# A change to a kernel

A Trainium2 kernel in Tile for eight cores. Each change is traced through the code before it is run; then its result is given, and at the end why.

## The inputs

From the reference program:

~~~python
D_MODEL = 1024
BATCH = 1
SEQ = 1024
DEPTH = 1
HEAD_DIM = 64
HEADS_PER_GROUP = 8
DILATED_GROUPS = ((128, 1), (512, 4), (2048, 16))
N_ATTN_HEADS = HEADS_PER_GROUP * len(DILATED_GROUPS)
ATTN_QKV_WIDTH = N_ATTN_HEADS * HEAD_DIM
ATTN_OUT_WIDTH = HEADS_PER_GROUP * HEAD_DIM
N_FOURIER_GROUPS = 4
FOURIER_GROUP_DIM = 128
FOURIER_WIDTH = N_FOURIER_GROUPS * FOURIER_GROUP_DIM
D_FF = 4 * D_MODEL
NUM_BUCKETS = 32
REL_MAX_DISTANCE = 1024
Q_OFF = 0
K_OFF = Q_OFF + ATTN_QKV_WIDTH
V_OFF = K_OFF + ATTN_QKV_WIDTH
F_OFF = V_OFF + ATTN_QKV_WIDTH
GA_OFF = F_OFF + FOURIER_WIDTH
GF_OFF = GA_OFF + D_MODEL
IN_WIDTH = GF_OFF + D_MODEL
DEEPNORM_ALPHA = (2 * DEPTH) ** 0.25
DEEPNORM_BETA = (8 * DEPTH) ** -0.25
LN_EPS = 1e-5
NEG_INF = -1e30
kernel_name = "hybrid_fourier_dilated_attn_encoder"
_drawn_inputs = setup_float32
def setup_float32(seed: int = 0) -> dict:
    key = jax.random.key(0)
    ks = jax.random.split(key, 16)
    f32 = jnp.float32
    nrm = lambda k, shape, scale: jax.random.normal(k, shape, f32) * scale
    return {
        "x": nrm(ks[0], (BATCH, SEQ, D_MODEL), 1.0),
        "rel_bias": nrm(ks[1], (NUM_BUCKETS, N_ATTN_HEADS), 0.1),
        "w_in": nrm(ks[2], (DEPTH, D_MODEL, IN_WIDTH), D_MODEL ** -0.5),
        "w_fourier_out": nrm(ks[3], (DEPTH, FOURIER_WIDTH, D_MODEL), DEEPNORM_BETA * FOURIER_WIDTH ** -0.5),
        "w_attn_out": nrm(ks[4], (DEPTH, ATTN_OUT_WIDTH, D_MODEL), DEEPNORM_BETA * ATTN_OUT_WIDTH ** -0.5),
        "w_out": nrm(ks[5], (DEPTH, D_MODEL, D_MODEL), DEEPNORM_BETA * D_MODEL ** -0.5),
        "ln1_g": 1.0 + nrm(ks[6], (DEPTH, D_MODEL), 0.02),
        "ln1_b": nrm(ks[7], (DEPTH, D_MODEL), 0.02),
        "w_up": nrm(ks[8], (DEPTH, D_MODEL, D_FF), D_MODEL ** -0.5),
        "b_up": nrm(ks[9], (DEPTH, D_FF), 0.02),
        "w_down": nrm(ks[10], (DEPTH, D_FF, D_MODEL), DEEPNORM_BETA * D_FF ** -0.5),
        "b_down": nrm(ks[11], (DEPTH, D_MODEL), 0.02),
        "ln2_g": 1.0 + nrm(ks[12], (DEPTH, D_MODEL), 0.02),
        "ln2_b": nrm(ks[13], (DEPTH, D_MODEL), 0.02),
    }
def setup_float32(seed=0):
    import zlib
    import numpy as np
    out = dict(_drawn_inputs(seed))
    spreads = {}
    factors = {'rel_bias': 8.0,
     'w_attn_out': 3.436,
     'ln1_b': 2.766,
     'b_up': 4.658,
     'b_down': 3.946,
     'ln2_g': 2.889,
     'ln2_b': 2.747}
    for name, (base, spread) in spreads.items():
        noise = np.random.default_rng([zlib.crc32(name.encode()), seed]).standard_normal(out[name].shape)
        drawn = base * np.exp(spread * noise) if base else spread * noise
        out[name] = __import__('jax').numpy.asarray(drawn.astype(out[name].dtype))
    for name, factor in factors.items():
        out[name] = (out[name] * factor).astype(out[name].dtype)
    return out
def setup_inputs():
    return {k: jnp.asarray(v).astype(jnp.bfloat16) for k, v in setup_float32(0).items()}
~~~

## The kernel

This version passes the check below. Parts that the changes do not touch are left out, as marked.

~~~python
import math
import numpy as np
import ml_dtypes
import concourse.bass as bass
from concourse import mybir
from concourse.masks import make_identity
BF = mybir.dt.bfloat16
F32 = mybir.dt.float32
ACT = mybir.ActivationFunctionType
OP = mybir.AluOpType
GROUPS = [list(range(8))]
ALPHA = 2.0 ** 0.25
EPS = 1e-5
NEG = -1e30
W = 384
CORES = ("core_a", "core_b", "hbm")
def input_shard_spec():
    return {
        "w_fourier_out": (None, None, CORES),
        "w_attn_out": (None, None, CORES),
        "w_up": (None, None, CORES),
        "b_up": (None, CORES),
        "w_down": (None, CORES, None),
    }
# ... lines 25 to 30 left out
def _bias_onehot():
    oh = np.zeros((33, 6, W), np.float32)
    for g, d in enumerate((1, 4, 16)):
        for rev in range(2):
            i = np.arange(W)
            rel = (192 - i) if rev else (i - 192)
            if g < 2:
                b, ok = _buckets(rel * d), np.abs(rel) <= 64
            else:
                b, ok = _buckets(rel // 2 * d), (rel % 2 == 0) & (np.abs(rel) <= 126)
            oh[b[ok], 2 * g + rev, i[ok]] = 1.0
            oh[32, 2 * g + rev, i[~ok]] = NEG
    return oh.reshape(33, 6 * W).astype(ml_dtypes.bfloat16)
def _chan_dft():
    ch = np.arange(64)[:, None]
    t = np.zeros((8, 64, 128), np.float64)
    for c in range(8):
        j = 2 * np.arange(64)[None, :] + c % 2
        a = 2 * np.pi * ((ch * j) % 128) / 128
        t[c, :, 0:64] = np.cos(a) / math.sqrt(128)
        t[c, :, 64:128] = np.sin(a) / math.sqrt(128)
    return t.reshape(8 * 64, 128).astype(ml_dtypes.bfloat16)
def _fold_sign():
    s = np.ones((8, 128), np.float32)
    s[1::2] = -1.0
    return s.reshape(1024, 1)
def _seq_dft():
    s = np.arange(512)
    a = 2 * np.pi * ((s[:, None] * s[None, :]) % 1024) / 1024
    t = np.stack([np.cos(a) / 32, np.sin(a) / 32], 0)
    return t.reshape(1024, 512).astype(ml_dtypes.bfloat16)
def _f32_consts():
    signs = ((1, 1, 1, 1), (1, -1, 1, -1), (1, 1, -1, -1), (1, -1, -1, 1))
    c = np.zeros((4, 128, 128), np.float32)
    for j, sg in enumerate(signs):
        for b in range(4):
            for b2 in range(4):
                for t in range(32):
                    c[j, 32 * b + t, 32 * b2 + t] = sg[b] / 4
    return np.ascontiguousarray(c.transpose(1, 0, 2)).reshape(128, 512)
def _red_onehot():
    c = np.zeros((128, 2, 32), np.float32)
    for s in range(2):
        for p in range(128):
            c[p, s, 16 * s + p % 16] = 1.0
    return c.reshape(128, 64).astype(ml_dtypes.bfloat16)
def _alt():
    r = np.where(np.arange(512) % 2 == 0, 1.0, -1.0) / 32
    return r.reshape(1, 512).astype(ml_dtypes.bfloat16)
def _weave(a, b):
    n, m = len(a), len(b)
    j = 0
    for i, f in enumerate(a):
        f()
        while j < m and (j + 1) * n <= (i + 1) * m:
            b[j]()
            j += 1
    for f in b[j:]:
        f()
def kernel(tc, ins, outs):
    with tc.manual_schedule(engines={mybir.EngineType.PE, mybir.EngineType.Activation, mybir.EngineType.DVE, mybir.EngineType.Pool}):
        _kernel(tc, ins, outs)
def _kernel(tc, ins, outs):
    nc = tc.nc
    out = outs[0]
    pid = nc.sync.partition_id()
    pida = nc.scalar.partition_id()
    oh_d = nc.inline_tensor(_bias_onehot(), name="oh_d")
    cd_d = nc.inline_tensor(_chan_dft(), name="cd_d")
    sd_d = nc.inline_tensor(_seq_dft(), name="sd_d")
    fc_d = nc.inline_tensor(_f32_consts(), name="fc_d")
    ro_d = nc.inline_tensor(_red_onehot(), name="ro_d")
    al_d = nc.inline_tensor(_alt(), name="al_d")
    sg_d = nc.inline_tensor(_fold_sign(), name="sg_d")
    with (
        tc.sbuf_pool(name="sb", bufs=1) as sb,
        tc.sbuf_pool(name="wk", bufs=2) as wk,
        tc.psum_pool(name="ps", bufs=1) as ps,
        tc.tile_pool(name="dr", bufs=1, space=bass.MemoryType.DRAM) as dr,
        nc.allow_non_contiguous_dma(reason="small strided loads"),
        nc.allow_low_precision(reason="bf16 max"),
    ):
        def mm_tile(dt=F32, n=512):
            return ps.tile([128, n], dt, name="mm", tag="mm", bufs=3)
        def s_tile():
            return ps.tile([128, 512], F32, name="s", tag="s", bufs=3)
        def acc_tile():
            return ps.tile([128, 512], F32, name="acc", tag="acc", bufs=1)
        def sm_tile(shape, dt=F32):
            return ps.tile(shape, dt, name="sm", tag="sm", bufs=1)
        wz = sb.tile([128, 512], BF, name="wz")
        nc.vector.memset(wz[:], 0.0)
        def warm(n, w):
            pw = s_tile()
            for i in range(n):
                nc.tensor.matmul(pw[:, 0:w], wz[:, 0:128], wz[:, 0:w], start=True, stop=True, skip_group_check=True)
        warm(24, 128)
        w_in = ins["w_in"][0].rearrange("(k p) c -> p k c", p=128)
        tab = sb.tile([33, 3], BF, name="tab")
        nc.vector.memset(tab[32:33], 1.0)
        nc.sync.dma_start(
            out=tab[0:32],
            in_=ins["rel_bias"].rearrange("b (g h) -> b g h", h=8)[:, :, bass.ds(pid, 1)].rearrange("b g o -> b (g o)"),
        )
        xk = sb.tile([128, 8, 128], BF, name="xk")
        nc.sync.dma_start(out=xk[:], in_=ins["x"][0].rearrange("(t p) d -> p t d", p=128)[:, :, bass.ds(pid * 128, 128)])
        oh = sb.tile([33, 6 * W], BF, name="oh", tag="early2")
        nc.scalar.dma_start(out=oh[:], in_=oh_d[:, :])
        wq = sb.tile([128, 8, 3, 128], BF, name="wq", tag="wqh", bufs=2)
        wv = sb.tile([128, 8, 3, 64], BF, name="wv", tag="wqh", bufs=2)
        def head_cols(sec, g, i):
            o = 1536 * sec + 512 * g
            return w_in[:, :, o:o + 512][:, :, bass.ds(i * 64, 64)]
        for g in range(3):
            for c in range(2):
                nc.sync.dma_start(out=wq[:, :, g, 64 * c:64 * c + 64], in_=head_cols(c, g, pid))
        gb = sb.tile([128, 5, 256], BF, name="gb")
        for i, nm in enumerate(("ln1_g", "ln1_b", "b_down", "ln2_g", "ln2_b")):
            for c in range(4):
                nc.sync.dma_start(out=gb[32 * c:32 * c + 32, i, :], in_=ins[nm][0:1, 256 * c:256 * c + 256].to_broadcast([32, 256]))
        al = sb.tile([1, 512], BF, name="al")
        nc.sync.dma_start(out=al[:], in_=al_d[:, :])
        alc = sb.tile([128, 1], BF, name="alc")
        nc.sync.dma_start(out=alc[:], in_=al_d[0:1, 0:128].rearrange("o p -> p o"))
        bu16 = sb.tile([128, 4], BF, name="bu16")
        nc.sync.dma_start(out=bu16[:], in_=ins["b_up"][0].rearrange("(m p) -> p m", p=128))
        fc = sb.tile([128, 512], F32, name="fc")
        nc.sync.dma_start(out=fc[:], in_=fc_d[:, :])
        ro = sb.tile([128, 2, 32], BF, name="ro")
        nc.sync.dma_start(out=ro[:].rearrange("p s t -> p (s t)"), in_=ro_d[:, :])
        ident = sb.tile([128, 128], BF, name="ident")
        make_identity(nc, ident[:])
        xm = sb.tile([128, 1024], BF, name="xm")
        xT = sb.tile([128, 8, 1024], BF, name="xT", tag="xt")
        big = sb.tile([128, 8, 1024], BF, name="bigr", tag="big")
        mTs = [sb.tile([128, 8, 64], BF, name=f"mTall{h}") for h in range(2)]
        hTs = [sb.tile([128, 8, 512], BF, name=f"hT{h}") for h in range(2)]
        cm = tc.collective(replica_groups=GROUPS, shared_outs=[xT[:], big[:], mTs[0][:], mTs[1][:], hTs[0][:]], sems=9)
        cc = cm.__enter__()
        def send(i, dst, src, cc=cc, **kw):
            inc = cc.remote_dma_broadcast_einops(dst, src, remote_sem=cc.sems[i], **kw)
            cc.wait_inc(cc.sems[i], inc, acquire=[dst])
        ag = dict(repeat="R p f -> S p R f")
        tabr = sb.tile([33, 3, 128], BF, name="tabr")
        nc.vector.tensor_copy(tabr[:], tab[:].unsqueeze(2).to_broadcast([33, 3, 128]))
        px = mm_tile(BF, 1024)
        for t in range(8):
            nc.tensor.transpose(px[:, t * 128:(t + 1) * 128], xk[:, t, :], ident[:])
        nc.vector.tensor_copy(xm[:, 0:256], px[:, 0:256])
        nc.scalar.copy(xm[:, 256:512], px[:, 256:512])
        nc.vector.tensor_copy(xm[:, 512:1024], px[:, 512:1024])
        for i, (a, b) in enumerate(((0, 256), (256, 512), (512, 1024))):
            send(i, xT[:, :, a:b], xm[:, a:b], **ag)
        V = sb.tile([128, 3, 8, 128], BF, name="V")
        nc.gpsimd.memset(V[:, :, :, 64:128], 1.0)
        Q = sb.tile([65, 3, 1024], BF, name="Q")
        K = sb.tile([65, 3, 1024], BF, name="K")
        nc.gpsimd.memset(K[64:65], 1.0)
        mhalf = sb.tile([128, 2], F32, name="mhalf")
        nc.gpsimd.memset(mhalf[:], -0.5)
        svs = [sb.tile([128, 2, 8], F32, name=f"sv{i}") for i in range(6)]
        for sv in svs:
            nc.gpsimd.memset(sv[:], math.sqrt(EPS))
        wf = sb.tile([128, 8, 128], BF, name="wf")
        sg = sb.tile([128, 1], F32, name="sg")
        cd = sb.tile([64, 128], BF, name="cd")
        wg = sb.tile([128, 8, 2, 128], BF, name="wg")
        sd = sb.tile([128, 2, 4, 512], BF, name="sd", tag="sdd")
        wy = sb.tile([128, 8, 128], BF, name="wy")
        wo = sb.tile([128, 8, 1024], BF, name="wo")
        xr = sb.tile([128, 2, 2, 256], BF, name="xr")
        wu = sb.tile([128, 8, 512], BF, name="wu")
        wd = sb.tile([128, 4, 1024], BF, name="wd")
        def load_v():
            for g in range(3):
                nc.scalar.dma_start(out=wv[:, :, g, :], in_=head_cols(2, g, pida))
        def load_f():
            nc.scalar.dma_start(out=wf[:], in_=w_in[:, :, 4608:5120][:, :, bass.ds((pida // 2) * 128, 128)])
            nc.scalar.dma_start(out=sg[:], in_=sg_d[bass.ds(pida * 128, 128), :])
            nc.scalar.dma_start(out=cd[:], in_=cd_d[bass.ds(pida * 64, 64), :])
        def load_sd():
            for f in range(2):
                nc.scalar.dma_start(out=sd[:, f], in_=sd_d[512 * f:512 * f + 512, :].rearrange("(t p) s -> p t s", p=128))
        def load_g():
            for i in range(2):
                nc.scalar.dma_start(out=wg[:, :, i, :], in_=w_in[:, :, 5120 + 1024 * i:6144 + 1024 * i][:, :, bass.ds(pida * 128, 128)])
        def load_y():
            nc.scalar.dma_start(out=wy[0:64], in_=ins["w_attn_out"][0].rearrange("(r e) c -> e r c", e=64))
            for i in range(2):
                nc.scalar.dma_start(
                    out=wy[64:128, i:8:2, :], in_=ins["w_fourier_out"][0].rearrange("(g m p) c -> m p g c", g=4, p=2)[:, i])
        def load_x():
            for h in range(2):
                for c in range(4):
                    nc.scalar.dma_start(
                        out=xr[32 * c:32 * c + 32, h],
                        in_=ins["x"][0, 512 * h:512 * h + 512, 256 * c:256 * c + 256][bass.ds(pida * 64, 64), :].rearrange("(q t) f -> t q f", q=2))
        def load_o():
            for i in range(4):
                nc.scalar.dma_start(out=wo[:, 2 * i:2 * i + 2], in_=ins["w_out"][0, 256 * i:256 * i + 256].rearrange("(k p) c -> p k c", p=128))
        def load_mlp():
            for i in range(2):
                nc.scalar.dma_start(out=wu[:, 4 * i:4 * i + 4], in_=ins["w_up"][0, 512 * i:512 * i + 512].rearrange("(k p) c -> p k c", p=128))
            for i in range(2):
                nc.scalar.dma_start(out=wd[:, 2 * i:2 * i + 2], in_=ins["w_down"][0, 256 * i:256 * i + 256].rearrange("(k p) c -> p k c", p=128))
        vsb = sb.tile([128, 6, W], BF, name="vsb", tag="early")
        for i in range(6):
            p = mm_tile()
            nc.tensor.matmul(p[:, 0:W], tabr[:, i // 2, :], oh[:, i * W:(i + 1) * W], start=True, stop=True)
            if i % 2:
                nc.scalar.activation(vsb[:, i, :], p[:, 0:W], ACT.Copy, scale=8.0)
            else:
                nc.vector.tensor_scalar(vsb[:, i, :], p[:, 0:W], 8.0, None, OP.mult)
        vdr = dr.tile([6, 128 * W], BF, name="vdr")
        nc.scalar.dma_start(out=vdr[:].rearrange("v (p w) -> p v w", p=128), in_=vsb[:])
        toe = vdr[:, 128:128 + 128 * (W - 1)].rearrange("v (p w) -> p v w", w=W - 1)
        BT = sb.tile([128, 6, 256], BF, name="BT")
        nc.gpsimd.dma_start(out=BT[:], in_=toe[:, :, 0:256])
        warm(2, 512)
        def evac_qk(n, g, p):
            nc.scalar.copy(Q[0:64, g, n * 512:(n + 1) * 512], p[0:64, :])
            nc.vector.tensor_copy(K[0:64, g, n * 512:(n + 1) * 512], p[64:128, :])
        def proj_qk(n, g):
            p = mm_tile()
            def mm(k):
                nc.tensor.matmul(p[:], wq[:, k, g, :], xT[:, k, n * 512:(n + 1) * 512], start=k == 0, stop=k == 7)
                if k == 7:
                    evac_qk(n, g, p)
            return [lambda k=k: mm(k) for k in range(8)]
        def toks(t, g, i):
            if g == 0:
                return t[:, 128 * i:128 * i + 128]
            if g == 1:
                s = 512 * (i // 4) + i % 4
                return t[:, s:s + 509:4]
            return t[:, i:i + 1017:8]
        mall = sb.tile([128, 24], F32, name="mall")
        def first_pass(g, i, dst):
            if g == 0:
                lo, hi = max(0, 128 * i - 64), min(1024, 128 * i + 192)
                kk, b0 = K[0:64, 0, lo:hi], lo - (128 * i - 64)
                bias = BT[:, 0, b0:b0 + hi - lo]
                n = hi - lo
            elif g == 1:
                h, r = divmod(i, 4)
                kk = K[0:64, 1, r + 4 * 64 * h:r + 4 * (64 * h + 191) + 1:4]
                bias = BT[:, 2, 64 - 64 * h:256 - 64 * h]
                n = 192
            else:
                kk = toks(K[0:64, 2, :], 2, i)
                bias = BT[:, 4, 64:192]
                n = 128
            nc.tensor.matmul(dst[:, 0:n], toks(Q[0:64, g, :], g, i), kk, start=True, stop=True, skip_group_check=True)
            c = g * 8 + i
            def reduce():
                junk = wk.tile([128, 256], BF, name="junk", tag="junk")
                nc.vector.tensor_tensor_reduce(junk[:, 0:n], dst[:, 0:n], bias, 1.0, NEG, OP.add, OP.max, mall[:, c:c + 1])
            return reduce
        def first_pass_pairs(g):
            def pair(i):
                st = s_tile()
                r0 = first_pass(g, i, st[:, 0:256])
                r1 = first_pass(g, i + 1, st[:, 256:512])
                r0()
                r1()
            return [lambda i=i: pair(i) for i in range(0, 8, 2)]
        def proj_v(g):
            p = mm_tile()
            def mm(i, k):
                nc.tensor.matmul(p[:, 64 * i:64 * i + 64], toks(xT[:, k, :], g, i), wv[:, k, g, :], start=k == 0, stop=k == 7, skip_group_check=True)
                if i == 7 and k == 7:
                    nc.scalar.copy(V[:, g, :, 0:64], p[:].rearrange("p (i c) -> p i c", i=8))
            return [lambda i=i, k=k: mm(i, k) for i in range(8) for k in range(8)]
        def run(*lists):
            for l in lists:
                for f in l:
                    f()
        pq = [mm_tile() for g in range(3)]
        for i in range(2):
            for g in range(3):
                for k in range(8):
                    nc.tensor.matmul(pq[g][:, 256 * i:256 * i + 256], wq[:, k, g, :], xT[:, k, 256 * i:256 * i + 256], start=k == 0, stop=k == 7, skip_group_check=True)
                if i:
                    evac_qk(0, g, pq[g])
                    (load_v, load_f, load_sd)[g]()
        fp0, fp1, fp2 = (first_pass_pairs(g) for g in range(3))
        run(proj_qk(1, 0))
        load_y()
        _weave(proj_qk(1, 1), fp0[0:1])
        _weave(proj_qk(1, 2), fp0[1:2])
        load_g()
        v0, v1, v2 = proj_v(0), proj_v(1), proj_v(2)
        _weave(v0 + v1, fp0[2:] + fp1 + fp2)
        w64 = sb.tile([128, 8, 64], BF, name="w64")
        u_sb = sb.tile([64, 1024], BF, name="u_sb")
        load_x()
        load_o()
        def gate(h, i):
            p = mm_tile()
            for k in range(8):
                nc.tensor.matmul(p[:], wg[:, k, i, :], xT[:, k, 512 * h:512 * h + 512], start=k == 0, stop=k == 7)
            tg = sb.tile([128, 512], BF, name=f"tg{h}{i}")
            nc.scalar.activation(tg[:], p[:], ACT.Tanh, scale=0.5)
            return tg
        mneg = sb.tile([128, 24], BF, name="mneg")
        nc.vector.tensor_scalar(mneg[:], mall[:], -1.0, None, OP.mult)
        pm = sm_tile([24, 128], BF)
        nc.tensor.transpose(pm[:], mneg[:], ident[:])
        mT = sb.tile([24, 128], BF, name="mT")
        nc.vector.tensor_copy(mT[:], pm[:])
        nc.vector.scalar_tensor_tensor(w64[:], wf[:, :, 64:128], sg[:, 0:1], wf[:, :, 0:64], OP.mult, OP.add)
        mrow = sb.tile([65, 24, 128], BF, name="mrow", tag="early")
        nc.sync.dma_start(out=mrow[64:65], in_=mT[:])
        run(v2)
        pu = mm_tile()
        for k in range(8):
            for n in range(2):
                nc.tensor.matmul(pu[64 * n:64 * n + 64, :], w64[:, k, :], xT[:, k, n * 512:(n + 1) * 512], start=k == 0, stop=k == 7, skip_group_check=True)
        mr0 = mrow[64:65, 0:8, :].rearrange("o a b -> o (a b)")
        mr1 = mrow[64:65, 8:16, :].rearrange("o (h r) p -> o h p r", h=2)
        mr2 = mrow[64:65, 16:24, :].rearrange("o r n -> o n r")
        mt = sb.tile([65, 1024], BF, name="mt", tag="early2")
        def union_max(h):
            sl = slice(512 * h, 512 * h + 512)
            nc.vector.tensor_tensor(
                mt[64:65, sl].rearrange("o (p r) -> o p r", r=4), mr0[:, sl].rearrange("o (p r) -> o p r", r=4), mr1[:, h], OP.min)
            nc.vector.tensor_tensor(
                Q[64:65, 0, sl].rearrange("o (n r) -> o n r", r=8), mt[64:65, sl].rearrange("o (n r) -> o n r", r=8), mr2[:, 64 * h:64 * h + 64, :], OP.min)
            nc.scalar.copy(Q[64:65, 1, sl], Q[64:65, 0, sl])
            nc.vector.tensor_copy(Q[64:65, 2, sl], Q[64:65, 0, sl])
# ... lines 361 to 364 left out
        ue = sb.tile([64, 512], BF, name="ue")
        uo = sb.tile([64, 512], BF, name="uo")
        nc.gpsimd.memset(uo[:, 0:1], 0.0)
        nc.gpsimd.tensor_copy(ue[:, 0:1], u_sb[:, 0:1])
        nc.vector.tensor_tensor(ue[:, 1:512], u_sb[:, 1:512], u_sb[:, 1023:512:-1], OP.add)
        nc.vector.tensor_tensor(uo[:, 1:512], u_sb[:, 1:512], u_sb[:, 1023:512:-1], OP.subtract)
        load_mlp()
        aF = sb.tile([128, 1024], BF, name="aF")
        zc = sb.tile([128, 4, 64], BF, name="zc")
        zs = sb.tile([128, 4, 64], BF, name="zs")
        zn = sb.tile([128, 4, 64], BF, name="zn")
        z1 = sb.tile([1, 64], BF, name="z1")
# ... lines 377 to 404 left out
        def regions(h):
            r = []
            for j in range(8):
                lo, hi = max(512 * h, 128 * j - 64), min(512 * h + 512, 128 * j + 192)
                if lo < hi:
                    b0 = lo - (128 * j - 64)
                    r.append((0, j, hi - lo, BT[:, 1, b0:b0 + hi - lo], (lo, 1)))
            for rr in range(4):
                for kt in range(2):
                    lo, hi = max(128 * h, 128 * kt - 64), min(128 * h + 128, 128 * kt + 192)
                    b0 = lo - (128 * kt - 64)
                    r.append((1, kt * 4 + rr, hi - lo, BT[:, 3, b0:b0 + hi - lo], (rr + 4 * lo, 4)))
            for i in range(8):
                r.append((2, i, 64, BT[:, 5, 64 + 64 * h:128 + 64 * h], (512 * h + i, 8)))
            return r
        def view(t, start, step, n):
            return t[:, start:start + step * (n - 1) + 1:step] if step > 1 else t[:, start:start + n]
        def pack(regs):
            banks, cur, used = [], [], 0
            for r in regs:
                if used + r[2] > 512 or (cur and cur[0][0][0] != r[0]):
                    banks.append((cur, used))
                    cur, used = [], 0
                cur.append((r, used))
                used += r[2]
            banks.append((cur, used))
            return banks
        def second_pass(h):
            nc.scalar.preload_act_table_set("natural_log_exp_and_others")
            acc = acc_tile()
            banks = pack(regions(h))
            pts = []
            def scores(bi):
                regs, used = banks[bi]
                st = s_tile()
                for (g, kt, n, bias, (s0, sp)), o in regs:
                    nc.tensor.matmul(st[:, o:o + n], ident[:], bias, start=True, stop=False, skip_group_check=True)
                    nc.tensor.matmul(st[:, o:o + n], toks(K[0:65, g, :], g, kt), view(Q[0:65, g, :], s0, sp, n), start=False, stop=True, skip_group_check=True)
                pt = wk.tile([128, 512], BF, name="pt", tag="pt", bufs=3)
                nc.scalar.activation(pt[:, 0:used], st[:, 0:used], ACT.Exp, scale=0.125)
                pts.append(pt)
            def values(bi):
                regs, used = banks[bi]
                for ri, ((g, kt, n, bias, (s0, sp)), o) in enumerate(regs):
                    nc.tensor.matmul(
                        view(acc[:], s0 - 512 * h, sp, n), V[:, g, kt, :], pts[bi][:, o:o + n],
                        start=bi == 0 and ri == 0, stop=bi == len(banks) - 1 and ri == len(regs) - 1, skip_group_check=True)
            nb = len(banks)
            def step(b):
                if b < nb:
                    scores(b)
                if b >= 2:
                    values(b - 2)
            def divide():
                rec = wk.tile([64, 512], F32, name="rec", tag="rec", bufs=1)
                nc.scalar.activation(rec[:], acc[64:128, :], ACT.Ln)
                nc.scalar.activation(rec[:], rec[:], ACT.Exp, scale=-1.0)
                nc.vector.tensor_tensor(aF[0:64, 512 * h:512 * h + 512], acc[0:64, :], rec[:], OP.mult)
            return [lambda b=b: step(b) for b in range(nb + 2)], divide
        def merge(h):
            ya, yf = mm_tile(), mm_tile()
            c = slice(512 * h, 512 * h + 512)
            for r in range(8):
                nc.tensor.matmul(ya[:], wy[0:64, r, :], big[0:64, r, c], start=r == 0, stop=r == 7)
                nc.tensor.matmul(yf[:], wy[64:128, r, :], big[64:128, r, c], start=r == 0, stop=r == 7)
            m1 = wk.tile([128, 512], BF, name="m1", tag="m1", bufs=1)
            m2 = wk.tile([128, 512], BF, name="m2", tag="m2", bufs=1)
            mg = sb.tile([128, 512], BF, name=f"mg{h}")
            nc.vector.scalar_tensor_tensor(m1[:], tgs[h, 0][:], 1.0, ya[:], OP.add, OP.mult)
            nc.vector.scalar_tensor_tensor(m2[:], tgs[h, 1][:], 1.0, yf[:], OP.add, OP.mult)
            nc.vector.tensor_tensor(mg[:], m1[:], m2[:], OP.add)
            return mg
        def ln_a(r, nq):
            st6 = wk.tile([128, 2, 6], F32, name="st6", tag="st6")
            mv = wk.tile([128, 2, 2], F32, name="mv", tag="mv")
            for q in range(nq):
                nc.vector.bn_stats(st6[:, q, :], r[:, q, :])
            for q in range(nq):
                nc.vector.bn_aggr(mv[:, q, :], st6[:, q, :])
            return mv
        def ln_b(mv, nq):
            pst = sm_tile([128, 2, 8])
            nc.tensor.matmul(pst[:, 0:nq, 0:2], fc[:, 0:128], mv[:, 0:nq, :], start=True, stop=True, skip_group_check=True)
            for j in range(3):
                nc.tensor.matmul(pst[:, 0:nq, 2 + j], fc[:, 128 * (j + 1):128 * (j + 2)], mv[:, 0:nq, 0], start=True, stop=True, skip_group_check=True)
            return pst
        def ln_c(r, nq, gi, dst, sv, pst):
            nc.vector.tensor_copy(sv[:, 0:nq, 0:5], pst[:, 0:nq, 0:5])
            vv = wk.tile([128, 2], F32, name="vv", tag="vv")
            jk = wk.tile([128, 4], F32, name="jk", tag="jk")
            for q in range(nq):
                nc.vector.tensor_tensor_reduce(jk[:], sv[:, q, 2:6], sv[:, q, 2:6], 1.0, sv[:, q, 1:2], OP.mult, OP.add, vv[:, q:q + 1])
            rstd = wk.tile([128, 2], F32, name="rstd", tag="rstd")
            nc.gpsimd.tensor_tensor(rstd[:, 0:nq], vv[:, 0:nq], mhalf[:, 0:nq], OP.pow)
            t = wk.tile([128, 2, 256], F32, name="lnt", tag="lnt", bufs=1)
            for q in range(nq):
                nc.vector.scalar_tensor_tensor(t[:, q, :], r[:, q, :], sv[:, q, 0:1], gb[:, gi, :], OP.subtract, OP.mult)
            for q in range(nq):
                nc.vector.scalar_tensor_tensor(dst[:, q, :], t[:, q, :], rstd[:, q:q + 1], gb[:, gi + 1, :], OP.mult, OP.add)
        hss = [sb.tile([128, 2, 256], BF, name=f"hs{h}") for h in range(2)]
        hls = [sb.tile([128, 8, 64], BF, name=f"hl{h}") for h in range(2)]
        hbs = [sb.tile([128, 2, 256], F32, name=f"hb{h}") for h in range(2)]
        def out_proj(h):
# ... lines 508 to 514 left out
            r1 = wk.tile([128, 2, 256], F32, name="r1", tag="r1")
# ... lines 516 to 530 left out
        def residual2(h):
            for q in range(2):
                nc.vector.scalar_tensor_tensor(hbs[h][:, q, :], hss[h][:, q, :], ALPHA, gb[:, 2, :], OP.mult, OP.add)
# ... lines 534 to 543 left out
        bu = sb.tile([128, 4], F32, name="bu")
        nc.gpsimd.tensor_copy(bu[:], bu16[:])
        xa = sb.tile([128, 2, 512], F32, name="xa")
        nc.gpsimd.tensor_scalar(xa[:], xr[:].rearrange("p h q f -> p h (q f)"), ALPHA, 0.0, OP.mult, OP.add)
        tgs[0, 0] = gate(0, 0)
        tgs[0, 1] = gate(0, 1)
        mg = merge(0)
        send(5, mTs[0][:], mg[:].rearrange("p (s t) -> p s t", s=8), **a2a)
        steps, divide = second_pass(1)
        half = (len(steps) + 1) // 2
        run(steps[0:half])
        r1 = out_proj(0)
        mv = ln_a(r1, 2)
        run(steps[half:])
        divide()
        send(7, big[0:64, :, 512:1024], aF[0:64, 512:1024], **ag)
        pst = ln_b(mv, 2)
# ... lines 561 to 569 left out
        e_all = sb.tile([128, 8, 1024], BF, name="e_all", tag="xt")
        oa = sb.tile([128, 4, 8, 256], BF, name="oa", tag="big")
        dd = sb.tile([128, 4, 1024], BF, name="dd", tag="sdd")
        os_ = sb.tile([128, 4, 256], BF, name="os_")
        h1s = [sb.tile([128, 4, 512], BF, name=f"h1{h}", tag="wqh", bufs=2) for h in range(2)]
        def mlp_up(h, m):
            p = mm_tile()
            for k in range(8):
                nc.tensor.matmul(p[:].rearrange("p (r t) -> p r t", r=8), wu[:, k, m * 128:(m + 1) * 128], hTs[h][:, :, k * 64:(k + 1) * 64], start=k == 0, stop=k == 7)
            a = wk.tile([128, 512], BF, name="a", tag="a")
            nc.scalar.activation(a[:].rearrange("p (s r t) -> p r s t", s=4, r=8), p[:].rearrange("p (r s t) -> p r s t", r=8, s=4), ACT.Relu, bias=bu[:, m:m + 1])
            nc.vector.tensor_tensor(h1s[h][:, m, :], a[:], a[:], OP.mult)
        def mlp_down(cc, h, s, hook=None):
            d = dd[:, s, :]
            for c in range(2):
                p = mm_tile()
                for m in range(4):
                    nc.tensor.matmul(p[:], h1s[h][:, m, 128 * s:128 * s + 128], wd[:, m, 512 * c:512 * c + 512], start=m == 0, stop=m == 3)
                if hook and not c:
                    hook()
                if c:
                    nc.vector.tensor_copy(d[:, 512:1024], p[:])
                else:
                    nc.scalar.copy(d[:, 0:512], p[:])
            i = 4 * h + s
            inc = cc.remote_dma_broadcast_einops(e_all[:, i, :], d, remote_sem=cc.sems[i], rearrange="R (S t) f -> S (R t) f", sizes={"t": 16})
            cc.wait_inc(cc.sems[i], inc, acquire=[e_all[:, i, :]])
        def reduce(pr, h, s):
            for c in range(4):
                nc.tensor.matmul(
                    pr[32 * c:32 * c + 32, 0:256], ro[:, s % 2, :], e_all[:, 4 * h + s, 256 * c:256 * c + 256],
                    start=s % 2 == 0, stop=s % 2 == 1, skip_group_check=True)
        def fin_a(h, q, pr):
            r2 = wk.tile([128, 1, 256], F32, name="r2", tag="r2")
            nc.vector.tensor_tensor(r2[:, 0, :], pr[:, 0:256], hbs[h][:, q, :], OP.add)
            return r2, ln_a(r2, 1)
        def fin_c(cc, h, q, r2, pst):
            i = 2 * h + q
            ln_c(r2, 1, 3, os_[:, i:i + 1, :], svs[2 + i], pst)
            send(8 + i, oa[:, i], os_[:, i, :], cc=cc, **ag)
            for c in range(4):
                o = out[0, 512 * h:512 * h + 512, 256 * c:256 * c + 256].rearrange("(r q t) f -> q t r f", r=8, q=2)
                (nc.scalar if c % 2 and i == 3 else nc.sync).dma_start(out=o[q], in_=oa[32 * c:32 * c + 32, i])
        mlp_up(0, 0)
        r1 = out_proj(1)
        mv = ln_a(r1, 2)
        mlp_up(0, 1)
        pst = ln_b(mv, 2)
# ... lines 618 to 620 left out
        with tc.collective(replica_groups=GROUPS, shared_outs=[e_all[:], oa[:], hTs[1][:]], sems=13, stream="mlp") as cc:
# ... lines 622 to 646 left out
            mlp_down(cc, 1, 2)
            pr = s_tile()
            reduce(pr, 1, 0)
            reduce(pr, 1, 1)
            r2, mv = fin_a(1, 0, pr)
            pst = []
            mlp_down(cc, 1, 3, lambda: pst.append(ln_b(mv, 1)))
            fin_c(cc, 1, 0, r2, pst[0])
            pr = s_tile()
            reduce(pr, 1, 2)
            reduce(pr, 1, 3)
            r2, mv = fin_a(1, 1, pr)
            pst = ln_b(mv, 1)
            fin_c(cc, 1, 1, r2, pst)
~~~

## The check

Each version is built for the chip and then run in the instruction-level simulator with its race detector on. The run must end, and the outputs must be finite and agree with the reference within bounds. A version can fail by a data race, a semaphore race, a deadlock, NaN or inf, wrong values, a read of memory that it has not written, or a refusal by the build. The simulator fills memory that was never written with NaN and refuses most reads of bytes that still belong to an earlier tile. Tile gives a tile its slot at its first write; tiles of one tag take their slots in the order in which the code first writes them, while other ready work may be reordered; a deadlock over slots is found when the kernel is built.

## Change 1, to the kernel above

~~~diff
--- before.py
+++ after.py
@@ -60,14 +60,15 @@
     t = np.stack([np.cos(a) / 32, np.sin(a) / 32], 0)
     return t.reshape(1024, 512).astype(ml_dtypes.bfloat16)
 def _f32_consts():
-    signs = ((1, 1, 1, 1), (1, -1, 1, -1), (1, 1, -1, -1), (1, -1, -1, 1))
-    c = np.zeros((4, 128, 128), np.float32)
-    for j, sg in enumerate(signs):
-        for b in range(4):
-            for b2 in range(4):
-                for t in range(32):
-                    c[j, 32 * b + t, 32 * b2 + t] = sg[b] / 4
-    return np.ascontiguousarray(c.transpose(1, 0, 2)).reshape(128, 512)
+    c = np.zeros((128, 131), np.float32)
+    for b in range(4):
+        for b2 in range(4):
+            for t in range(32):
+                c[32 * b + t, 32 * b2 + t] = 0.25
+    for j, sg in enumerate(((1, -1, 1, -1), (1, 1, -1, -1), (1, -1, -1, 1))):
+        for p in range(128):
+            c[p, 128 + j] = sg[p // 32]
+    return c
 def _red_onehot():
     c = np.zeros((128, 2, 32), np.float32)
     for s in range(2):
@@ -88,19 +89,19 @@
     for f in b[j:]:
         f()
 def kernel(tc, ins, outs):
-    with tc.manual_schedule(engines={mybir.EngineType.PE, mybir.EngineType.Activation, mybir.EngineType.DVE, mybir.EngineType.Pool}):
+    with tc.manual_schedule():
         _kernel(tc, ins, outs)
 def _kernel(tc, ins, outs):
     nc = tc.nc
     out = outs[0]
     pid = nc.sync.partition_id()
-    pida = nc.scalar.partition_id()
     oh_d = nc.inline_tensor(_bias_onehot(), name="oh_d")
     cd_d = nc.inline_tensor(_chan_dft(), name="cd_d")
     sd_d = nc.inline_tensor(_seq_dft(), name="sd_d")
     fc_d = nc.inline_tensor(_f32_consts(), name="fc_d")
     ro_d = nc.inline_tensor(_red_onehot(), name="ro_d")
     al_d = nc.inline_tensor(_alt(), name="al_d")
+    fl_d = nc.inline_tensor(np.eye(128, dtype=np.float32)[::-1].astype(ml_dtypes.bfloat16), name="fl_d")
     sg_d = nc.inline_tensor(_fold_sign(), name="sg_d")
     with (
         tc.sbuf_pool(name="sb", bufs=1) as sb,
@@ -136,28 +137,15 @@
         nc.sync.dma_start(out=xk[:], in_=ins["x"][0].rearrange("(t p) d -> p t d", p=128)[:, :, bass.ds(pid * 128, 128)])
         oh = sb.tile([33, 6 * W], BF, name="oh", tag="early2")
         nc.scalar.dma_start(out=oh[:], in_=oh_d[:, :])
+        flip = sb.tile([128, 128], BF, name="flip")
+        nc.scalar.dma_start(out=flip[:], in_=fl_d[:, :])
         wq = sb.tile([128, 8, 3, 128], BF, name="wq", tag="wqh", bufs=2)
         wv = sb.tile([128, 8, 3, 64], BF, name="wv", tag="wqh", bufs=2)
-        def head_cols(sec, g, i):
-            o = 1536 * sec + 512 * g
-            return w_in[:, :, o:o + 512][:, :, bass.ds(i * 64, 64)]
-        for g in range(3):
+        def load_qk(g):
             for c in range(2):
-                nc.sync.dma_start(out=wq[:, :, g, 64 * c:64 * c + 64], in_=head_cols(c, g, pid))
-        gb = sb.tile([128, 5, 256], BF, name="gb")
-        for i, nm in enumerate(("ln1_g", "ln1_b", "b_down", "ln2_g", "ln2_b")):
-            for c in range(4):
-                nc.sync.dma_start(out=gb[32 * c:32 * c + 32, i, :], in_=ins[nm][0:1, 256 * c:256 * c + 256].to_broadcast([32, 256]))
-        al = sb.tile([1, 512], BF, name="al")
-        nc.sync.dma_start(out=al[:], in_=al_d[:, :])
-        alc = sb.tile([128, 1], BF, name="alc")
-        nc.sync.dma_start(out=alc[:], in_=al_d[0:1, 0:128].rearrange("o p -> p o"))
-        bu16 = sb.tile([128, 4], BF, name="bu16")
-        nc.sync.dma_start(out=bu16[:], in_=ins["b_up"][0].rearrange("(m p) -> p m", p=128))
-        fc = sb.tile([128, 512], F32, name="fc")
-        nc.sync.dma_start(out=fc[:], in_=fc_d[:, :])
-        ro = sb.tile([128, 2, 32], BF, name="ro")
-        nc.sync.dma_start(out=ro[:].rearrange("p s t -> p (s t)"), in_=ro_d[:, :])
+                o = 1536 * c + 512 * g
+                nc.sync.dma_start(out=wq[:, :, g, 64 * c:64 * c + 64], in_=w_in[:, :, o:o + 512][:, :, bass.ds(pid * 64, 64)])
+        load_qk(0)
         ident = sb.tile([128, 128], BF, name="ident")
         make_identity(nc, ident[:])
         xm = sb.tile([128, 1024], BF, name="xm")
@@ -171,16 +159,17 @@
             inc = cc.remote_dma_broadcast_einops(dst, src, remote_sem=cc.sems[i], **kw)
             cc.wait_inc(cc.sems[i], inc, acquire=[dst])
         ag = dict(repeat="R p f -> S p R f")
-        tabr = sb.tile([33, 3, 128], BF, name="tabr")
-        nc.vector.tensor_copy(tabr[:], tab[:].unsqueeze(2).to_broadcast([33, 3, 128]))
         px = mm_tile(BF, 1024)
         for t in range(8):
             nc.tensor.transpose(px[:, t * 128:(t + 1) * 128], xk[:, t, :], ident[:])
         nc.vector.tensor_copy(xm[:, 0:256], px[:, 0:256])
+        nc.vector.memset(wq[0:1, 0, 1, 0:1], 0.0)
         nc.scalar.copy(xm[:, 256:512], px[:, 256:512])
         nc.vector.tensor_copy(xm[:, 512:1024], px[:, 512:1024])
         for i, (a, b) in enumerate(((0, 256), (256, 512), (512, 1024))):
             send(i, xT[:, :, a:b], xm[:, a:b], **ag)
+        load_qk(1)
+        load_qk(2)
         V = sb.tile([128, 3, 8, 128], BF, name="V")
         nc.gpsimd.memset(V[:, :, :, 64:128], 1.0)
         Q = sb.tile([65, 3, 1024], BF, name="Q")
@@ -201,52 +190,60 @@
         xr = sb.tile([128, 2, 2, 256], BF, name="xr")
         wu = sb.tile([128, 8, 512], BF, name="wu")
         wd = sb.tile([128, 4, 1024], BF, name="wd")
-        def load_v():
-            for g in range(3):
-                nc.scalar.dma_start(out=wv[:, :, g, :], in_=head_cols(2, g, pida))
-        def load_f():
-            nc.scalar.dma_start(out=wf[:], in_=w_in[:, :, 4608:5120][:, :, bass.ds((pida // 2) * 128, 128)])
-            nc.scalar.dma_start(out=sg[:], in_=sg_d[bass.ds(pida * 128, 128), :])
-            nc.scalar.dma_start(out=cd[:], in_=cd_d[bass.ds(pida * 64, 64), :])
-        def load_sd():
-            for f in range(2):
-                nc.scalar.dma_start(out=sd[:, f], in_=sd_d[512 * f:512 * f + 512, :].rearrange("(t p) s -> p t s", p=128))
-        def load_g():
-            for i in range(2):
-                nc.scalar.dma_start(out=wg[:, :, i, :], in_=w_in[:, :, 5120 + 1024 * i:6144 + 1024 * i][:, :, bass.ds(pida * 128, 128)])
-        def load_y():
-            nc.scalar.dma_start(out=wy[0:64], in_=ins["w_attn_out"][0].rearrange("(r e) c -> e r c", e=64))
-            for i in range(2):
-                nc.scalar.dma_start(
-                    out=wy[64:128, i:8:2, :], in_=ins["w_fourier_out"][0].rearrange("(g m p) c -> m p g c", g=4, p=2)[:, i])
-        def load_x():
+        for g in range(3):
+            o = 3072 + 512 * g
+            nc.sync.dma_start(out=wv[:, :, g, :], in_=w_in[:, :, o:o + 512][:, :, bass.ds(pid * 64, 64)])
+        vsb = sb.tile([1, 6, W], BF, name="vsb", tag="early")
+        for i in range(6):
+            p = mm_tile()
+            nc.tensor.matmul(p[0:1, 0:W], tab[:, i // 2:i // 2 + 1], oh[:, i * W:(i + 1) * W], start=True, stop=True)
+            if i % 2:
+                nc.scalar.activation(vsb[:, i, :], p[0:1, 0:W], ACT.Copy, scale=8.0)
+            else:
+                nc.vector.tensor_scalar(vsb[:, i, :], p[0:1, 0:W], 8.0, None, OP.mult)
+        vdr = dr.tile([6, W], BF, name="vdr")
+        nc.scalar.dma_start(out=vdr[:].unsqueeze(0), in_=vsb[:])
+        BT = sb.tile([128, 6, 256], BF, name="BT")
+        va = vdr[:]
+        nc.scalar.dma_start(out=BT[:], in_=bass.AP(va.tensor, va.offset + 1, [[1, 128], [W, 6], [1, 256]]))
+        nc.sync.dma_start(out=wf[:], in_=w_in[:, :, 4608:5120][:, :, bass.ds((pid // 2) * 128, 128)])
+        nc.sync.dma_start(out=sg[:], in_=sg_d[bass.ds(pid * 128, 128), :])
+        nc.sync.dma_start(out=cd[:], in_=cd_d[bass.ds(pid * 64, 64), :])
+        al = sb.tile([1, 512], BF, name="al")
+        nc.sync.dma_start(out=al[:], in_=al_d[:, :])
+        alc = sb.tile([128, 1], BF, name="alc")
+        nc.sync.dma_start(out=alc[:], in_=al_d[0:1, 0:128].rearrange("o p -> p o"))
+        for f in range(2):
+            nc.sync.dma_start(out=sd[:, f], in_=sd_d[512 * f:512 * f + 512, :].rearrange("(t p) s -> p t s", p=128))
+        for i in range(2):
+            nc.sync.dma_start(out=wg[:, :, i, :], in_=w_in[:, :, 5120 + 1024 * i:6144 + 1024 * i][:, :, bass.ds(pid * 128, 128)])
+        nc.sync.dma_start(out=wy[0:64], in_=ins["w_attn_out"][0].rearrange("(r e) c -> e r c", e=64))
+        for i in range(2):
+            nc.sync.dma_start(
+                out=wy[64:128, i:8:2, :], in_=ins["w_fourier_out"][0].rearrange("(g m p) c -> m p g c", g=4, p=2)[:, i])
+        gb = sb.tile([128, 5, 256], BF, name="gb")
+        for i, nm in enumerate(("ln1_g", "ln1_b", "b_down", "ln2_g", "ln2_b")):
+            for c in range(4):
+                nc.sync.dma_start(out=gb[32 * c:32 * c + 32, i, :], in_=ins[nm][0:1, 256 * c:256 * c + 256].to_broadcast([32, 256]))
+        bu16 = sb.tile([128, 4], BF, name="bu16")
+        nc.sync.dma_start(out=bu16[:], in_=ins["b_up"][0].rearrange("(m p) -> p m", p=128))
+        fc = sb.tile([128, 131], F32, name="fc")
+        nc.sync.dma_start(out=fc[:], in_=fc_d[:, :])
+        ro = sb.tile([128, 2, 32], BF, name="ro")
+        nc.sync.dma_start(out=ro[:].rearrange("p s t -> p (s t)"), in_=ro_d[:, :])
+        def load_late():
+            nc.gpsimd.memset(xr[0:1, 0, 0, 0:1], 0.0)
             for h in range(2):
                 for c in range(4):
-                    nc.scalar.dma_start(
+                    nc.sync.dma_start(
                         out=xr[32 * c:32 * c + 32, h],
-                        in_=ins["x"][0, 512 * h:512 * h + 512, 256 * c:256 * c + 256][bass.ds(pida * 64, 64), :].rearrange("(q t) f -> t q f", q=2))
-        def load_o():
+                        in_=ins["x"][0, 512 * h:512 * h + 512, 256 * c:256 * c + 256][bass.ds(pid * 64, 64), :].rearrange("(q t) f -> t q f", q=2))
             for i in range(4):
-                nc.scalar.dma_start(out=wo[:, 2 * i:2 * i + 2], in_=ins["w_out"][0, 256 * i:256 * i + 256].rearrange("(k p) c -> p k c", p=128))
-        def load_mlp():
+                nc.sync.dma_start(out=wo[:, 2 * i:2 * i + 2], in_=ins["w_out"][0, 256 * i:256 * i + 256].rearrange("(k p) c -> p k c", p=128))
             for i in range(2):
-                nc.scalar.dma_start(out=wu[:, 4 * i:4 * i + 4], in_=ins["w_up"][0, 512 * i:512 * i + 512].rearrange("(k p) c -> p k c", p=128))
+                nc.sync.dma_start(out=wu[:, 4 * i:4 * i + 4], in_=ins["w_up"][0, 512 * i:512 * i + 512].rearrange("(k p) c -> p k c", p=128))
             for i in range(2):
-                nc.scalar.dma_start(out=wd[:, 2 * i:2 * i + 2], in_=ins["w_down"][0, 256 * i:256 * i + 256].rearrange("(k p) c -> p k c", p=128))
-        vsb = sb.tile([128, 6, W], BF, name="vsb", tag="early")
-        for i in range(6):
-            p = mm_tile()
-            nc.tensor.matmul(p[:, 0:W], tabr[:, i // 2, :], oh[:, i * W:(i + 1) * W], start=True, stop=True)
-            if i % 2:
-                nc.scalar.activation(vsb[:, i, :], p[:, 0:W], ACT.Copy, scale=8.0)
-            else:
-                nc.vector.tensor_scalar(vsb[:, i, :], p[:, 0:W], 8.0, None, OP.mult)
-        vdr = dr.tile([6, 128 * W], BF, name="vdr")
-        nc.scalar.dma_start(out=vdr[:].rearrange("v (p w) -> p v w", p=128), in_=vsb[:])
-        toe = vdr[:, 128:128 + 128 * (W - 1)].rearrange("v (p w) -> p v w", w=W - 1)
-        BT = sb.tile([128, 6, 256], BF, name="BT")
-        nc.gpsimd.dma_start(out=BT[:], in_=toe[:, :, 0:256])
-        warm(2, 512)
+                nc.sync.dma_start(out=wd[:, 2 * i:2 * i + 2], in_=ins["w_down"][0, 256 * i:256 * i + 256].rearrange("(k p) c -> p k c", p=128))
         def evac_qk(n, g, p):
             nc.scalar.copy(Q[0:64, g, n * 512:(n + 1) * 512], p[0:64, :])
             nc.vector.tensor_copy(K[0:64, g, n * 512:(n + 1) * 512], p[64:128, :])
@@ -269,16 +266,16 @@
             if g == 0:
                 lo, hi = max(0, 128 * i - 64), min(1024, 128 * i + 192)
                 kk, b0 = K[0:64, 0, lo:hi], lo - (128 * i - 64)
-                bias = BT[:, 0, b0:b0 + hi - lo]
+                bias = BN[:, 0, b0:b0 + hi - lo]
                 n = hi - lo
             elif g == 1:
                 h, r = divmod(i, 4)
                 kk = K[0:64, 1, r + 4 * 64 * h:r + 4 * (64 * h + 191) + 1:4]
-                bias = BT[:, 2, 64 - 64 * h:256 - 64 * h]
+                bias = BN[:, 1, 64 - 64 * h:256 - 64 * h]
                 n = 192
             else:
                 kk = toks(K[0:64, 2, :], 2, i)
-                bias = BT[:, 4, 64:192]
+                bias = BN[:, 2, 64:192]
                 n = 128
             nc.tensor.matmul(dst[:, 0:n], toks(Q[0:64, g, :], g, i), kk, start=True, stop=True, skip_group_check=True)
             c = g * 8 + i
@@ -305,26 +302,35 @@
             for l in lists:
                 for f in l:
                     f()
-        pq = [mm_tile() for g in range(3)]
+        def proj_qk0(g, i, p):
+            for k in range(8):
+                nc.tensor.matmul(p[:, 256 * i:256 * i + 256], wq[:, k, g, :], xT[:, k, 256 * i:256 * i + 256], start=k == 0, stop=k == 7, skip_group_check=True)
+            if i:
+                evac_qk(0, g, p)
+        pq = [mm_tile() for g in range(2)]
         for i in range(2):
-            for g in range(3):
-                for k in range(8):
-                    nc.tensor.matmul(pq[g][:, 256 * i:256 * i + 256], wq[:, k, g, :], xT[:, k, 256 * i:256 * i + 256], start=k == 0, stop=k == 7, skip_group_check=True)
-                if i:
-                    evac_qk(0, g, pq[g])
-                    (load_v, load_f, load_sd)[g]()
+            for g in range(2):
+                proj_qk0(g, i, pq[g])
         fp0, fp1, fp2 = (first_pass_pairs(g) for g in range(3))
-        run(proj_qk(1, 0))
-        load_y()
-        _weave(proj_qk(1, 1), fp0[0:1])
-        _weave(proj_qk(1, 2), fp0[1:2])
-        load_g()
+        run(proj_qk(1, 0), proj_qk(1, 1))
+        fp01 = fp0 + fp1
+        BN = sb.tile([128, 3, 256], BF, name="BN")
+        p, p2 = s_tile(), s_tile()
+        for g in range(3):
+            nc.tensor.matmul((p if g < 2 else p2)[:, 256 * (g % 2):256 * (g % 2) + 256], flip[:], BT[:, 2 * g, :], start=True, stop=True, skip_group_check=True)
+        nc.vector.tensor_copy(BN[:, 0:2, :].rearrange("p g j -> p (g j)"), p[:])
+        nc.scalar.copy(BN[:, 2, :], p2[:, 0:256])
+        p = mm_tile()
+        proj_qk0(2, 0, p)
+        run(fp01[0:1])
+        proj_qk0(2, 1, p)
+        run(fp01[1:2])
+        _weave(proj_qk(1, 2), fp01[2:4])
         v0, v1, v2 = proj_v(0), proj_v(1), proj_v(2)
-        _weave(v0 + v1, fp0[2:] + fp1 + fp2)
+        _weave(v0 + v1, fp01[4:] + fp2)
+        nc.scalar.preload_act_table_set("natural_log_exp_and_others")
         w64 = sb.tile([128, 8, 64], BF, name="w64")
         u_sb = sb.tile([64, 1024], BF, name="u_sb")
-        load_x()
-        load_o()
         def gate(h, i):
             p = mm_tile()
             for k in range(8):
@@ -340,7 +346,7 @@
         nc.vector.tensor_copy(mT[:], pm[:])
         nc.vector.scalar_tensor_tensor(w64[:], wf[:, :, 64:128], sg[:, 0:1], wf[:, :, 0:64], OP.mult, OP.add)
         mrow = sb.tile([65, 24, 128], BF, name="mrow", tag="early")
-        nc.sync.dma_start(out=mrow[64:65], in_=mT[:])
+        nc.scalar.dma_start(out=mrow[64:65], in_=mT[:])
         run(v2)
         pu = mm_tile()
         for k in range(8):
@@ -368,7 +374,7 @@
         nc.gpsimd.tensor_copy(ue[:, 0:1], u_sb[:, 0:1])
         nc.vector.tensor_tensor(ue[:, 1:512], u_sb[:, 1:512], u_sb[:, 1023:512:-1], OP.add)
         nc.vector.tensor_tensor(uo[:, 1:512], u_sb[:, 1:512], u_sb[:, 1023:512:-1], OP.subtract)
-        load_mlp()
+        load_late()
         aF = sb.tile([128, 1024], BF, name="aF")
         zc = sb.tile([128, 4, 64], BF, name="zc")
         zs = sb.tile([128, 4, 64], BF, name="zs")
@@ -430,7 +436,6 @@
             banks.append((cur, used))
             return banks
         def second_pass(h):
-            nc.scalar.preload_act_table_set("natural_log_exp_and_others")
             acc = acc_tile()
             banks = pack(regions(h))
             pts = []
@@ -438,7 +443,7 @@
                 regs, used = banks[bi]
                 st = s_tile()
                 for (g, kt, n, bias, (s0, sp)), o in regs:
-                    nc.tensor.matmul(st[:, o:o + n], ident[:], bias, start=True, stop=False, skip_group_check=True)
+                    nc.tensor.matmul(st[:, o:o + n], flip[:], bias, start=True, stop=False, skip_group_check=True)
                     nc.tensor.matmul(st[:, o:o + n], toks(K[0:65, g, :], g, kt), view(Q[0:65, g, :], s0, sp, n), start=False, stop=True, skip_group_check=True)
                 pt = wk.tile([128, 512], BF, name="pt", tag="pt", bufs=3)
                 nc.scalar.activation(pt[:, 0:used], st[:, 0:used], ACT.Exp, scale=0.125)
@@ -476,17 +481,17 @@
             return mg
         def ln_a(r, nq):
             st6 = wk.tile([128, 2, 6], F32, name="st6", tag="st6")
-            mv = wk.tile([128, 2, 2], F32, name="mv", tag="mv")
+            mv = wk.tile([128, 2, 5], F32, name="mv", tag="mv")
             for q in range(nq):
                 nc.vector.bn_stats(st6[:, q, :], r[:, q, :])
             for q in range(nq):
-                nc.vector.bn_aggr(mv[:, q, :], st6[:, q, :])
+                nc.vector.bn_aggr(mv[:, q, 0:2], st6[:, q, :])
+            nc.vector.tensor_tensor(
+                mv[:, 0:nq, 2:5], mv[:, 0:nq, 0:1].to_broadcast([128, nq, 3]), fc[:, 128:131].unsqueeze(1).to_broadcast([128, nq, 3]), OP.mult)
             return mv
         def ln_b(mv, nq):
-            pst = sm_tile([128, 2, 8])
-            nc.tensor.matmul(pst[:, 0:nq, 0:2], fc[:, 0:128], mv[:, 0:nq, :], start=True, stop=True, skip_group_check=True)
-            for j in range(3):
-                nc.tensor.matmul(pst[:, 0:nq, 2 + j], fc[:, 128 * (j + 1):128 * (j + 2)], mv[:, 0:nq, 0], start=True, stop=True, skip_group_check=True)
+            pst = sm_tile([128, 2, 5])
+            nc.tensor.matmul(pst[:, 0:nq, :], fc[:, 0:128], mv[:, 0:nq, :], start=True, stop=True)
             return pst
         def ln_c(r, nq, gi, dst, sv, pst):
             nc.vector.tensor_copy(sv[:, 0:nq, 0:5], pst[:, 0:nq, 0:5])
@@ -549,6 +554,7 @@
         tgs[0, 1] = gate(0, 1)
         mg = merge(0)
         send(5, mTs[0][:], mg[:].rearrange("p (s t) -> p s t", s=8), **a2a)
+        nc.scalar.preload_act_table_set("natural_log_exp_and_others")
         steps, divide = second_pass(1)
         half = (len(steps) + 1) // 2
         run(steps[0:half])
@@ -579,14 +585,12 @@
             a = wk.tile([128, 512], BF, name="a", tag="a")
             nc.scalar.activation(a[:].rearrange("p (s r t) -> p r s t", s=4, r=8), p[:].rearrange("p (r s t) -> p r s t", r=8, s=4), ACT.Relu, bias=bu[:, m:m + 1])
             nc.vector.tensor_tensor(h1s[h][:, m, :], a[:], a[:], OP.mult)
-        def mlp_down(cc, h, s, hook=None):
+        def mlp_down(cc, h, s):
             d = dd[:, s, :]
             for c in range(2):
                 p = mm_tile()
                 for m in range(4):
                     nc.tensor.matmul(p[:], h1s[h][:, m, 128 * s:128 * s + 128], wd[:, m, 512 * c:512 * c + 512], start=m == 0, stop=m == 3)
-                if hook and not c:
-                    hook()
                 if c:
                     nc.vector.tensor_copy(d[:, 512:1024], p[:])
                 else:
@@ -649,9 +653,9 @@
             reduce(pr, 1, 0)
             reduce(pr, 1, 1)
             r2, mv = fin_a(1, 0, pr)
-            pst = []
-            mlp_down(cc, 1, 3, lambda: pst.append(ln_b(mv, 1)))
-            fin_c(cc, 1, 0, r2, pst[0])
+            mlp_down(cc, 1, 3)
+            pst = ln_b(mv, 1)
+            fin_c(cc, 1, 0, r2, pst)
             pr = s_tile()
             reduce(pr, 1, 2)
             reduce(pr, 1, 3)
~~~

### Trace

1. Inventory in diff order.
 - `_f32_consts`: [128,512] becomes [128,131], a 0.25 block averager plus three sign columns.
 - `manual_schedule()`: no engine set. `pida` is gone and `fl_d` (reversed identity) is new.
 - `flip` loads on the scalar queue. `load_qk(0)` runs early. gb, al, alc, bu16, fc and ro move later on sync.
 - `tabr` is removed. A one-element memset of `wq` is added, with `load_qk(1)` and `load_qk(2)` after the sends.
 - The scalar load helpers become inline sync loads plus `load_late`. `vsb` becomes [1,6,W], `vdr` [6,W], and `BT` comes from a hand-built access pattern. `warm(2, 512)` goes.
 - `first_pass` reads `BN` (new, [128,3,256]), built by `flip` matmuls into two `s` tiles. The projection order changes.
 - The `mrow` DMA moves to scalar, `second_pass` uses `flip`, and the table preloads move.
 - `ln_a`/`ln_b`: `mv` is [128,2,5] and there is one matmul into `pst` [128,2,5]. The hook of `mlp_down` goes.

2. Bias geometry. The old `toe` element (p,j) sits at 128 + p*383 + j = p*384 + (128-p+j), so the old BT[p,v,j] = v[128-p+j]. The new pattern starts at 1 with steps 1, W, 1, giving v[1+p+j]. The largest index is 1+127+255 = 383, the last element of W = 384, and for v=5 the flat index is 5*384+383 = 2303 of 2304. The read stays in bounds.

3. Does `flip` restore the old matrix? The Trainium skill (TensorE matmul page) gives `lhsT.T @ rhs`, so row m receives BT[127-m] = v[1+127-m+j] = v[128-m+j], the old value. A permutation of finite bf16 values in fp32 is exact. The masked value is about -8e30, and 0 times it is 0, so no NaN arises. `second_pass` uses `flip[:]` against BT indices 1, 3, 5, and `first_pass` uses BN 0, 1, 2, made from BT 0, 2, 4. The old indices 0, 2, 4 map one to one.

4. One-row bias. `tab[:, i // 2:i // 2 + 1]` is [33,1] and `oh` is [33,384], so the output is `p[0:1, 0:384]`, within one bank. Rows 0..31 of `tab` come from the DMA and row 32 from the memset. Both evacuations write partition 0 of `vsb`. The DMA writes `vdr[:].unsqueeze(0)`, [1,6,384], the same shape.

5. Is the `BT` load ordered after the `vdr` store? Both are on the scalar queue, but the Trainium skill (DMA page) says one queue does not order a read after an earlier write; the completion semaphore is needed. The AP is built on `va.tensor`, the tensor of the tile, so the access names the same tracked tile as the store and an edge can be formed over the whole read. The printed lines do not bypass the tile through another tensor. This remains the place with most residual risk.

6. `wq` memset. `wq[0:1, 0, 1, 0:1]` lies in group 1, and `load_qk(0)` writes group 0 only. `load_qk(1)` with c=0 writes columns 0:64 of group 1, partition 0 included, so the zero is overwritten, with a tracked write-after-write. The element is not left at zero. The matmuls of group 1 follow both loads.

7. Projection order, mm tag (3 slots). Writes run px, six bias tiles, pq[0], pq[1], qk(1,0), qk(1,1), the group 2 tile, qk(1,2), v0, v1, v2, pu. Each is evacuated before a third successor needs the slot. The group 2 tile stays open across `run(fp01[0:1])`, which uses only `s` tiles, so no cycle forms.

8. Are K and BN ready for each first pass? fp01[0] covers g=0, i=0,1, with hi = 320, from half 0. fp01[1] covers i=2,3, with hi = 576, needing half 1, which `proj_qk(1, 0)` wrote earlier. fp01[2:4] finishes g=0. fp1 follows qk(1,1). fp2 comes in the last weave, after `proj_qk(1, 2)`. The BN evacuations precede `run(fp01[0:1])`. The lists are lambdas, so the name `BN` exists when they run. 4 pairs in three groups make all 24 columns of `mall`.

9. PSUM for BN. `p` holds columns 0:256 and 256:512 for g=0,1, and `p2` holds g=2. The second `start=True` clears bits and not data, and nothing accumulates there. DVE reads `p` and ScalarE reads `p2`, which are different live tiles and so different banks; no collision follows. The evacuation `p[:]` covers 512 written columns, and `p2[:, 0:256]` covers 256 written ones.

10. LayerNorm. The old outputs were the average of (mean, var) and sign sums sg[b]/4 of the means. The new `mv[..., 2:5]` is mean times sg[p//32], and the 0.25 averager gives the same three sums. bn_aggr fills 0:2 and the multiply fills 2:5, so all five columns read by the matmul are written, for nq 1 and 2. Output `pst[:, 0:nq, :]` has 10 or 5 fp32 columns. `ln_c` copies 0:5, and index 5 of `sv` keeps sqrt(EPS). The multiply reads index 0 and writes 2:5, with no overlap. Both inputs start at partition 0, so the quadrant hazard of VectorE does not arise.

11. Loads on sync. Could the order deadlock? Sync waits for the DVE memset (which follows px and xk, both fed by earlier DMAs), then for the Pool memset in `load_late`. Pool first needs `u_sb`, from wf, sg, wv and xT, whose loads were queued earlier. `mrow` left the sync queue, and its scalar issue waits on `mT`, from DVE and PE work earlier in program order. `early` changes hands once the `vdr` store has read `vsb`. No cycle appears.

12. Late loads. The `xr` memset element lies in h=0, c=0, overwritten by the DMA. `xa`, `wo`, `wu` and `wd` are read after `load_late` in the printed code. gb, fc, ro and bu16 are all written before their printed readers. Lines 361 to 364 and parts of out_proj and the Fourier code are left out, and no guess is made about them.

13. Table preloads. The first precedes `second_pass(0)`'s place, and the second follows the Tanh gates and precedes `second_pass(1)`. The Trainium skill (ScalarE page) says the back end puts a load before every activation that needs one, so placement costs time and not values.

14. Space. Added: flip 256 B, BN 1536 B, mv 48 B. Removed: tabr 768 B, fc 1524 B. The net is about -450 B before padding. PSUM stays at 3+3+1+1 = 8 banks.

15. Weighing. Indices, shapes, slots and values agree at every changed place. The riskiest new access is the hand-built read of `vdr` into `BT`; `bass.AP(va.tensor, va.offset + 1, ...)` keeps it on the tracked tile and in bounds. A missed edge there would be a data race. The forecast is a pass.

Verdict before the run: it passes the check (chance of passing: 79 in 100).

### Result

The version passed the check.

## Why change 1 passed

A near version was refused by the build:

~~~text
ValueError: I-239: neuron-cc cannot compile the DMA traced at kernel.py:256. Its source access pattern on vdr_236 is [[-1, 128], [384, 6], [1, 256]] ([step, count] in elements, after Bass reshaped it to match the other side), starting at element 128. Dim 0 has a step of -1, and only a later dim may step backwards through DRAM. Issue one DMA for each step of dim 0, or copy in forward order and reorder afterwards (a matmul with a flipped identity reverses the partitions of finite values).
~~~

From that version to this one (the hunks that bear on the fault; 4 others are left out):

~~~diff
--- before.py
+++ after.py
@@ -102,4 +102,5 @@
     ro_d = nc.inline_tensor(_red_onehot(), name="ro_d")
     al_d = nc.inline_tensor(_alt(), name="al_d")
+    fl_d = nc.inline_tensor(np.eye(128, dtype=np.float32)[::-1].astype(ml_dtypes.bfloat16), name="fl_d")
     sg_d = nc.inline_tensor(_fold_sign(), name="sg_d")
     with (
@@ -135,6 +136,8 @@
         xk = sb.tile([128, 8, 128], BF, name="xk")
         nc.sync.dma_start(out=xk[:], in_=ins["x"][0].rearrange("(t p) d -> p t d", p=128)[:, :, bass.ds(pid * 128, 128)])
-        oh = sb.tile([33, 6 * W], BF, name="oh")
+        oh = sb.tile([33, 6 * W], BF, name="oh", tag="early2")
         nc.scalar.dma_start(out=oh[:], in_=oh_d[:, :])
+        flip = sb.tile([128, 128], BF, name="flip")
+        nc.scalar.dma_start(out=flip[:], in_=fl_d[:, :])
         wq = sb.tile([128, 8, 3, 128], BF, name="wq", tag="wqh", bufs=2)
         wv = sb.tile([128, 8, 3, 64], BF, name="wv", tag="wqh", bufs=2)
@@ -203,5 +206,5 @@
         BT = sb.tile([128, 6, 256], BF, name="BT")
         va = vdr[:]
-        nc.scalar.dma_start(out=BT[:], in_=bass.AP(va.tensor, va.offset + 128, [[-1, 128], [W, 6], [1, 256]]))
+        nc.scalar.dma_start(out=BT[:], in_=bass.AP(va.tensor, va.offset + 1, [[1, 128], [W, 6], [1, 256]]))
         nc.sync.dma_start(out=wf[:], in_=w_in[:, :, 4608:5120][:, :, bass.ds((pid // 2) * 128, 128)])
         nc.sync.dma_start(out=sg[:], in_=sg_d[bass.ds(pid * 128, 128), :])
@@ -265,14 +267,14 @@
                 lo, hi = max(0, 128 * i - 64), min(1024, 128 * i + 192)
                 kk, b0 = K[0:64, 0, lo:hi], lo - (128 * i - 64)
-                bias = BT[:, 0, b0:b0 + hi - lo]
+                bias = BN[:, 0, b0:b0 + hi - lo]
                 n = hi - lo
             elif g == 1:
                 h, r = divmod(i, 4)
                 kk = K[0:64, 1, r + 4 * 64 * h:r + 4 * (64 * h + 191) + 1:4]
-                bias = BT[:, 2, 64 - 64 * h:256 - 64 * h]
+                bias = BN[:, 1, 64 - 64 * h:256 - 64 * h]
                 n = 192
             else:
                 kk = toks(K[0:64, 2, :], 2, i)
-                bias = BT[:, 4, 64:192]
+                bias = BN[:, 2, 64:192]
                 n = 128
             nc.tensor.matmul(dst[:, 0:n], toks(Q[0:64, g, :], g, i), kk, start=True, stop=True, skip_group_check=True)
@@ -313,4 +315,10 @@
         run(proj_qk(1, 0), proj_qk(1, 1))
         fp01 = fp0 + fp1
+        BN = sb.tile([128, 3, 256], BF, name="BN")
+        p, p2 = s_tile(), s_tile()
+        for g in range(3):
+            nc.tensor.matmul((p if g < 2 else p2)[:, 256 * (g % 2):256 * (g % 2) + 256], flip[:], BT[:, 2 * g, :], start=True, stop=True, skip_group_check=True)
+        nc.vector.tensor_copy(BN[:, 0:2, :].rearrange("p g j -> p (g j)"), p[:])
+        nc.scalar.copy(BN[:, 2, :], p2[:, 0:256])
         p = mm_tile()
         proj_qk0(2, 0, p)
@@ -436,5 +444,5 @@
                 st = s_tile()
                 for (g, kt, n, bias, (s0, sp)), o in regs:
-                    nc.tensor.matmul(st[:, o:o + n], ident[:], bias, start=True, stop=False, skip_group_check=True)
+                    nc.tensor.matmul(st[:, o:o + n], flip[:], bias, start=True, stop=False, skip_group_check=True)
                     nc.tensor.matmul(st[:, o:o + n], toks(K[0:65, g, :], g, kt), view(Q[0:65, g, :], s0, sp, n), start=False, stop=True, skip_group_check=True)
                 pt = wk.tile([128, 512], BF, name="pt", tag="pt", bufs=3)
~~~

The place most easily broken is the bias table `BT`. The passing kernel needed `BT[p, v, j]` = v[128 − p + j], made by storing 128 copies of each row and reading them with pitch `W - 1`. The near version asked one DMA for the same values directly, with `va.offset + 128, [[-1, 128], [W, 6], [1, 256]]`. The build refused it: dim 0 has a step of -1, and "only a later dim may step backwards through DRAM". That rule comes from the message.

This version reads forward, `va.offset + 1, [[1, 128], [W, 6], [1, 256]]`, so `BT` holds v[1 + p + j], with its partitions reversed. The last element is 5·384 + 383 = 2303 of 2304, so the read stays inside `vdr`. The overlapping source rows are allowed: the Trainium skill's DMA page says a source may repeat.

The reversal is undone on the PE. `flip` gives row m the value BT[127 − m] = v[128 − m + j], the old one. The first pass gets it through `BN`, built from `BT[:, 2 * g, :]`; the second pass through `flip[:]` in place of `ident[:]`. The values are finite (masked ones about −8e30), so the zero products add nothing, as the message requires.

The trace in hindsight. Two steps are false in a clause, and neither clause changes the forecast. Step 12 says that `xa` and `wo` are read after `load_late` in the printed code, but no printed line reads either: the printed code only writes `xa` from `xr`, and the body of `out_proj` is left out. Step 11 lists `wv` and `xT` among the loads behind `u_sb`: the printed matmuls into `pu` read `w64` and `xT`, `wv` comes in because the matmuls of `v0`, `v1` and `v2` stand before them, and `xT` is filled by the remote sends.

Steps 2 and 3 decided the forecast: the forward index, its limit 2303, and the return to v[128 − m + j]. Recounted, step 14's sum is 256 + 1536 + 48 − 768 − 1524 = −452 bytes.

Step 2 tested bounds but not whether the build accepts the signs of the steps, the property on which the near version failed. Step 5 left the `vdr` store and `BT` load as an open doubt and rested partly on the tracking of `va.tensor`; the pass settles it for the checker. Step 11's producer of `u_sb` and step 13's place for the first second pass rest on left-out lines. A chip run was not run.

To carry over. When a DMA with a hand-built DRAM access pattern replaces a layout, check the sign of dim 0's step as well as the bounds. If a forward read leaves the partitions reversed, check that every consumer passes through the flip and that the values are finite.
